# A change to a kernel

A Trainium2 kernel in Tile. Each change is traced through the code before it is run; then its result is given, and at the end why.

## The inputs

From the reference program:

~~~python
D_MODEL = 1024
BATCH = 1
SEQ = 1024
DEPTH = 1
GRID_W = 64
CTX_LEN = 256
N_FOURIER_GROUPS = 4
FOURIER_GROUP_W = 128
FOURIER_W = N_FOURIER_GROUPS * FOURIER_GROUP_W
N_HEADS = 8
QK_NOPE = 64
QK_ROPE = 32
HEAD_QK = QK_NOPE + QK_ROPE
V_DIM = 64
Q_LORA = 256
KV_LORA = 128
MLA_W = N_HEADS * V_DIM
N_BRANCH = 2
D_FF = 4 * D_MODEL
D_IN = FOURIER_W + Q_LORA + KV_LORA + QK_ROPE + N_BRANCH * D_MODEL
ROPE_THETA = 10000.0
Q_BLOCK = 128
EPS = 1e-6
kernel_name = "hybrid_fourier_mla_dit_block"
_drawn_inputs = setup_inputs
def setup_inputs(seed: int = 0) -> dict:
    key = jax.random.key(seed)
    ks = jax.random.split(key, 24)
    D, L = D_MODEL, DEPTH
    def w(k, shape, fan_in, mult=1.0):
        return jax.random.normal(k, shape, jnp.float32) * (mult * fan_in ** -0.5)
    def gain(k, shape):
        return 1.0 + 0.05 * jax.random.normal(k, shape, jnp.float32)
    return {
        "x": jax.random.normal(ks[0], (BATCH, SEQ, D), jnp.float32),
        "c": jax.random.normal(ks[1], (BATCH, D), jnp.float32),
        "ctx": jax.random.normal(ks[2], (BATCH, CTX_LEN, D), jnp.float32),
        "c_ctx": jax.random.normal(ks[3], (D,), jnp.float32),
        "ada_w": w(ks[4], (L, D, 6 * D), D, 0.5),
        "ada_b": 0.02 * jax.random.normal(ks[5], (L, 6 * D), jnp.float32),
        "norm1_g": gain(ks[6], (L, D)),
        "norm2_g": gain(ks[7], (L, D)),
        "w_in": w(ks[8], (L, D, D_IN), D),
        "b_gate": 0.02 * jax.random.normal(ks[9], (L, N_BRANCH * D), jnp.float32),
        "w_fourier": w(ks[10], (L, FOURIER_W, D), FOURIER_W),
        "q_norm_g": gain(ks[11], (L, Q_LORA)),
        "w_qb": w(ks[12], (L, Q_LORA, N_HEADS * HEAD_QK), Q_LORA),
        "kv_norm_g": gain(ks[13], (L, KV_LORA)),
        "w_kvb": w(ks[14], (L, KV_LORA, N_HEADS * (QK_NOPE + V_DIM)), KV_LORA),
        "q_gain": gain(ks[15], (L, HEAD_QK)),
        "k_gain": gain(ks[16], (L, HEAD_QK)),
        "w_mla_o": w(ks[17], (L, MLA_W, D), MLA_W),
        "w_out": w(ks[18], (L, D, D), D),
        "w_up": w(ks[19], (L, D, D_FF), D),
        "w_down": w(ks[20], (L, D_FF, D), D_FF),
    }
def setup_inputs(seed=0):
    import zlib
    import numpy as np
    out = dict(_drawn_inputs(seed))
    spreads = {}
    factors = {'ctx': 8.0,
     'c_ctx': 6.662,
     'norm1_g': 7.972,
     'b_gate': 23.109,
     'q_norm_g': 8.0,
     'w_qb': 3.945,
     'kv_norm_g': 8.0,
     'q_gain': 8.0,
     'k_gain': 8.0,
     'norm2_g': 4.965}
    for name, (base, spread) in spreads.items():
        noise = np.random.default_rng([zlib.crc32(name.encode()), seed]).standard_normal(out[name].shape)
        drawn = base * np.exp(spread * noise) if base else spread * noise
        out[name] = __import__('jax').numpy.asarray(drawn.astype(out[name].dtype))
    for name, factor in factors.items():
        out[name] = (out[name] * factor).astype(out[name].dtype)
    return out
~~~

## The kernel

This version passes the check below.

~~~python
import math
from contextlib import ExitStack, nullcontext
import concourse.bass as bass
import concourse.tile as tile
from concourse import mybir
from concourse._compat import with_exitstack
from concourse.masks import make_identity
F32 = mybir.dt.float32
F32R = mybir.dt.float32r
F16 = mybir.dt.float16
BF16 = mybir.dt.bfloat16
I32 = mybir.dt.int32
AF = mybir.ActivationFunctionType
ALU = mybir.AluOpType
AX = mybir.AxisListType
P = 128
T = 1024
HF = 512
NC_ = 256
KB = 8
NH = 8
EPS = 1e-6
ADAB, N1G, N2G, BG, QNG, KVNG, QG, KG, KN = 0, 48, 56, 64, 80, 82, 83, 84, 85
LN_PS = 14.0 * math.log(2.0)
@with_exitstack
def hybrid_layer_kernel(ctx, tc, xT, ctxT, cvec, cctx, adaw, smalls, w_in4, w_in, w_qb, w_kvk, w_kvv, w_fo, w_f64,
                        w_mo, w_out, w_up, w_dn, tab, cch, sch, cpos, spos, alt, out):
    nc = tc.nc
    cst = ctx.enter_context(tc.tile_pool(name="cst", bufs=1))
    heap = ctx.enter_context(tc.tile_pool(name="heap", bufs=1))
    ps = ctx.enter_context(tc.tile_pool(name="ps", bufs=1, space=bass.MemoryType.PSUM))
    dp = ctx.enter_context(tc.tile_pool(name="dp", bufs=1, space=bass.MemoryType.DRAM))
    cnt = [0]
    def nm(s):
        cnt[0] += 1
        return f"{s}{cnt[0]}"
    def U(shape=(P, HF), dt=F32):
        return heap.tile(list(shape), dt, name=nm("u"), tag="u", bufs=58)
    def Tm(shape=(P, HF), dt=F32):
        return heap.tile(list(shape), dt, name=nm("t"), tag="t", bufs=8)
    def AB(shape, dt=F32):
        return heap.tile(list(shape), dt, name=nm("ab"), tag="ab", bufs=5)
    PB = {"p0": 2, "p1": 2, "p2": 2, "p4": 2}
    CYC = ["p0", "p1", "p2", "p4"]
    cyc = [0]
    def PS(tag=None, shape=(P, HF)):
        if tag is None:
            tag = CYC[cyc[0] % 4]
            cyc[0] += 1
        return ps.tile(list(shape), F32, name=nm("ps"), tag=tag, bufs=PB[tag])
    def D(shape, dt=F32):
        return dp.tile(list(shape), dt, name=nm("d"))
    def f32(ap):
        return ap.bitcast(F32)
    def mm(o, l, r, start, stop):
        return nc.tensor.matmul(o, lhsT=l, rhs=r, start=start, stop=stop)
    def mm3(o, trip, start=True, stop=True):
        n = len(trip)
        m0 = None
        for i, (lh, ll, rh, rl) in enumerate(trip):
            m = mm(o, lh, rh, start and i == 0, False)
            m0 = m0 or m
            mm(o, lh, rl, False, False)
            mm(o, ll, rh, False, stop and i == n - 1)
        return m0.ins
    def tt(o, a, b, op, eng=None):
        (eng or nc.vector).tensor_tensor(out=o, in0=a, in1=b, op=op)
    def stt(o, a, s, b, op0, op1):
        nc.vector.scalar_tensor_tensor(out=o, in0=a, scalar=s, in1=b, op0=op0, op1=op1)
    def act(o, i, f, **k):
        nc.scalar.activation(out=o, in_=i, func=f, **k)
    def split(src, h, l, eng=None):
        act(h, src, AF.Copy)
        tt(l, src, f32(h), ALU.subtract, eng)
    def wsplit(src, rows=P, cols=T, eng=None):
        raw = heap.tile([rows, cols], F32, name=nm("wr"), tag="wr", bufs=2)
        nc.sync.dma_start(out=raw, in_=src)
        h = heap.tile([rows, cols], F32R, name=nm("wh"), tag="wh", bufs=3)
        l = heap.tile([rows, cols], F32R, name=nm("wl"), tag="wl", bufs=3)
        split(raw, h, l, eng)
        return h, l
    def rchain(pin, inv, rows, n, mk):
        v = mk((rows, n))
        nc.vector.tensor_scalar(out=v, in0=pin, scalar1=inv, scalar2=EPS, op0=ALU.mult, op1=ALU.add)
        y = mk((rows, n))
        act(y, v, AF.Abs_reciprocal_sqrt)
        s = mk((rows, n))
        act(s, y, AF.Square)
        stt(v, v, -0.5, s, ALU.mult, ALU.mult)
        stt(s, v, 1.5, y, ALU.add, ALU.mult)
        return s
    sm = cst.tile([P, 86], F32, name="sm")
    nc.sync.dma_start(out=sm, in_=smalls)
    ones = cst.tile([P, P], F32, name="ones")
    nc.vector.memset(ones, 1.0)
    onesr = cst.tile([P, P], F32R, name="onesr")
    act(onesr, ones, AF.Copy)
    ident = cst.tile([P, P], F32, name="ident")
    make_identity(nc, ident)
    adam = cst.tile([P, 48], F32, name="adam")
    adac = cst.tile([P, 16], F32, name="adac")
    ax = cst.tile([P, 8], F32, name="ax")
    ac = cst.tile([P, 8], F32, name="ac")
    ax2 = cst.tile([P, 8], F32, name="ax2")
    g1h = cst.tile([P, 8], F32, name="g1h")
    bg2 = cst.tile([P, 16], F32, name="bg2")
    nc.vector.tensor_scalar_mul(out=bg2, in0=sm[:, BG:BG + 16], scalar1=0.5)
    qgs = cst.tile([P, 1], F32, name="qgs")
    nc.vector.tensor_scalar_mul(out=qgs, in0=sm[:, QG:QG + 1], scalar1=96.0 ** -0.5)
    lnps = cst.tile([P, 1], F32, name="lnps")
    nc.vector.memset(lnps, LN_PS)
    selq = cst.tile([P, 15], F32, name="selq")
    nc.vector.memset(selq, 0.0)
    nc.vector.memset(selq[:, 7:8], 1.0)
    selk = cst.tile([P, 14], F32, name="selk")
    nc.vector.memset(selk, 0.0)
    nc.vector.memset(selk[0:64, 6:7], 1.0)
    nc.vector.memset(selk[64:128, 7:8], 1.0)
    def ada(sil, blk, col, mk="wr"):
        bias = sm[:, ADAB + blk:ADAB + blk + 1]
        if mk == "u":
            for i in range(2):
                raw = U()
                nc.sync.dma_start(out=raw, in_=adaw[blk][:, i * HF:(i + 1) * HF])
                junk = Tm((P, HF), BF16)
                nc.vector.tensor_tensor_reduce(out=junk, in0=raw, in1=sil[i], scale=1.0,
                                               scalar=col if i else bias, op0=ALU.mult, op1=ALU.add, accum_out=col)
            return
        raw = AB((P, T)) if mk == "ab" else heap.tile([P, T], F32, name=nm("wr"), tag="wr", bufs=2)
        nc.sync.dma_start(out=raw, in_=adaw[blk])
        junk = Tm((P, T), BF16)
        nc.vector.tensor_tensor_reduce(out=junk, in0=raw, in1=sil, scale=1.0, scalar=bias,
                                       op0=ALU.mult, op1=ALU.add, accum_out=col)
    def stats_mm(o, sqs):
        for i, s in enumerate(sqs):
            mm(o, ones, s, i == 0, i == len(sqs) - 1)
    def modul(xk, a, R, b, h, l, n=HF, pool=False):
        t = Tm((P, n))
        stt(t, xk, a, R, ALU.mult, ALU.mult)
        if pool:
            act(t, t, AF.Identity, bias=b)
            split(t, h, l, nc.gpsimd)
            return
        act(h, t, AF.Identity, bias=b)
        stt(l, t, b, f32(h), ALU.add, ALU.subtract)
    gate_d = [[D([P, HF]) for _ in range(2)] for _ in range(16)]
    wq_d = [[D([96, HF]) for _ in range(2)] for _ in range(NH)]
    CN = [HF, HF, NC_]
    wk_d = [[D([P, CN[c]]) for c in range(3)] for _ in range(4)]
    kro_d = [D([32, CN[c]]) for c in range(3)]
    rq_d = [D([8, HF]) for _ in range(2)]
    rk_d = [D([8, CN[c]]) for c in range(3)]
    p_d = [D([P, 514]) for _ in range(2)] + [D([4, 514])]
    q_d = [D([P, HF]) for _ in range(2)]
    sil = heap.tile([P, T], F32, name="sil", tag="sil", bufs=1)
    nc.sync.dma_start(out=sil, in_=cvec.broadcast_to([P, T]))
    act(sil, sil, AF.Silu)
    silc = U(), U()
    hxh = [[None, None] for _ in range(KB)]
    hxl = [[None, None] for _ in range(KB)]
    def x_load(half, k):
        x = U()
        nc.sync.dma_start(out=x, in_=xT[k][:, half * HF:(half + 1) * HF])
        return x
    def x_sq(pst, x, j):
        sq = [Tm(), Tm()]
        for i in range(2):
            act(sq[i], x[i], AF.Square)
        tt(sq[0], sq[0], sq[1], ALU.add)
        mm(pst, ones, sq[0], j == 0, j == KB // 2 - 1)
    def hx_make(k, half, pool):
        h, l = U(dt=F32R), U(dt=F32R)
        modul(xs[half][k], ax[:, k:k + 1], R01[half], adam[:, k:k + 1], h, l, pool=pool)
        hxh[k][half], hxl[k][half] = h, l
    def ada1(k):
        ada(sil, 8 + k, adam[:, 8 + k:9 + k], "ab")
        stt(ax[:, k:k + 1], adam[:, 8 + k:9 + k], 1.0, sm[:, N1G + k:N1G + k + 1], ALU.add, ALU.mult)
        ada(sil, k, adam[:, k:k + 1], "ab")
    wk8 = []
    wpair = [None]
    def wk_load(k):
        raw = Tm()
        nc.sync.dma_start(out=raw, in_=w_in4[k])
        if k < 6:
            if k % 2 == 0:
                wpair[0] = (heap.tile([P, 2, HF], F32R, name=nm("wh"), tag="wh", bufs=3),
                            heap.tile([P, 2, HF], F32R, name=nm("wl"), tag="wl", bufs=3))
            h, l = wpair[0][0][:, k % 2], wpair[0][1][:, k % 2]
        else:
            h, l = U(dt=F32R), U(dt=F32R)
        split(raw, h, l, nc.gpsimd)
        wk8.append((h, l))
    xs, R01 = [[], []], []
    for half in range(2):
        pst = PS("p2")
        for j in range(KB // 2):
            xs[half] += [x_load(half, 2 * j), x_load(half, 2 * j + 1)]
            x_sq(pst, xs[half][2 * j:2 * j + 2], j)
            if j == 1 and half == 0:
                for i in range(2):
                    nc.sync.dma_start(out=silc[i], in_=cctx[:, i * HF:(i + 1) * HF].broadcast_to([P, HF]))
                    act(silc[i], silc[i], AF.Silu)
            if j == 3:
                ada1(half)
                wk_load(half)
        R01.append(rchain(pst, 1.0 / T, P, HF, U))
    acc4 = [[PS(t) for t in ("p0", "p1", "p2", "p4")] for _ in range(2)]
    for k in range(KB):
        if k + 2 < KB:
            ada1(k + 2)
            wk_load(k + 2)
        for half in range(2):
            hx_make(k, half, half == 0)
        for b in range(4):
            wh, wl = wk8[k]
            for half in range(2):
                mm3(acc4[half][b], [(wh[:, b * P:(b + 1) * P], wl[:, b * P:(b + 1) * P], hxh[k][half], hxl[k][half])],
                    k == 0, k == KB - 1)
    def wlist(w):
        return [w[0][:, k * P:(k + 1) * P] for k in range(KB)], [w[1][:, k * P:(k + 1) * P] for k in range(KB)]
    def blk_mm(o, w, ah, al):
        wh, wl = w if isinstance(w[0], list) else wlist(w)
        mm3(o, [(wh[k], wl[k], ah[k], al[k]) for k in range(len(ah))])
    hx_h = [[hxh[k][hf] for k in range(KB)] for hf in range(2)]
    hx_l = [[hxl[k][hf] for k in range(KB)] for hf in range(2)]
    kvl_h, kvl_l = [None] * 3, [None] * 3
    ql_h = [[None] * 2, [None] * 2]
    ql_l = [[None] * 2, [None] * 2]
    krsq = [None] * 3
    def copy_out(pt, n, mk):
        raw = mk((P, n))
        act(raw, pt[:, :n], AF.Copy)
        return raw
    def kv_evac(raw, c):
        n = CN[c]
        sq = Tm((P, n))
        act(sq, raw, AF.Square)
        pst = PS("p0")
        mm(pst[:, :n], ones, sq, True, True)
        R = rchain(pst[:, :n], 1.0 / P, P, n, Tm)
        stt(raw, raw, sm[:, KVNG:KVNG + 1], R, ALU.mult, ALU.mult)
        kvl_h[c], kvl_l[c] = U((P, n), F32R), U((P, n), F32R)
        split(raw, kvl_h[c], kvl_l[c])
    def kr_evac(pt, c):
        n = CN[c]
        sq = U((P, n))
        act(sq[64:96], pt[64:96, :n], AF.Square)
        krsq[c] = sq
        o = Tm((P, n))
        if c < 2:
            t2 = Tm((P, n))
            tb = Tm()
            nc.sync.dma_start(out=tb, in_=tab[:, c * HF:(c + 1) * HF])
            stt(o[64:96], pt[64:96, :n], sm[64:96, KG:KG + 1], tb[64:96], ALU.mult, ALU.mult)
            stt(t2[64:96], pt[96:128, :n], sm[96:128, KG:KG + 1], tb[96:128], ALU.mult, ALU.mult)
            tt(o[64:96], o[64:96], t2[64:96], ALU.add)
        else:
            nc.vector.tensor_scalar_mul(out=o[64:96], in0=pt[64:96, :n], scalar1=sm[64:96, KG:KG + 1])
        nc.sync.dma_start(out=kro_d[c], in_=o[64:96])
    def ql_evac(pts, c):
        raws, sqs = pts, []
        for raw in raws:
            sq = Tm()
            act(sq, raw, AF.Square)
            sqs.append(sq)
        pst = PS("p0")
        stats_mm(pst, sqs)
        R = rchain(pst, 1.0 / 256, P, HF, Tm)
        for i in range(2):
            stt(raws[i], raws[i], sm[:, QNG + i:QNG + i + 1], R, ALU.mult, ALU.mult)
            ql_h[c][i], ql_l[c][i] = U(dt=F32R), U(dt=F32R)
            split(raws[i], ql_h[c][i], ql_l[c][i])
    kvr = [copy_out(acc4[c][0], HF, U) for c in range(2)]
    for c in range(2):
        kr_evac(acc4[c][1], c)
    qlr = [[copy_out(p, HF, U) for p in acc4[c][2:4]] for c in range(2)]
    for c in range(2):
        kv_evac(kvr[c], c)
        ql_evac(qlr[c], c)
    ccht = cst.tile([P, 65], F32, name="ccht")
    nc.sync.dma_start(out=ccht, in_=cch)
    scht = cst.tile([P, 64], F32, name="scht")
    nc.sync.dma_start(out=scht, in_=sch)
    Ah, Al = AB((P, 4, 260), F32R), AB((P, 4, 260), F32R)
    Bh, Bl = AB((P, 4, 256), F32R), AB((P, 4, 256), F32R)
    a5 = U((1, 2, 260), F32R)
    gcyc = [0]
    def gtag():
        gcyc[0] += 1
        return ("p0", "p1")[gcyc[0] % 2]
    def f_group(g):
        w = wsplit(w_in[4 + g])
        pts = []
        for hf in (1, 0):
            p = PS(gtag())
            blk_mm(p, w, hx_h[hf], hx_l[hf])
            pts.append(p)
            if hf == 1:
                f1 = Tm()
                act(f1, p, AF.Copy)
        p0 = pts[1]
        fe, fo = Tm(), Tm()
        act(fe[:, 0:1], p0[:, 0:1], AF.Copy)
        nc.gpsimd.memset(fo[:, 0:1], 0.0)
        tt(fe[:, 1:], p0[:, 1:], f1[:, 1:], ALU.add)
        tt(fo[:, 1:], p0[:, 1:], f1[:, 1:], ALU.subtract)
        pa, pb = PS("p2"), PS("p2")
        pav = pa[:, 0:260].rearrange("p (n c) -> p n c", c=65)
        pbv = pb[:, 0:256].rearrange("p (n c) -> p n c", c=64)
        p5 = PS("p1")
        mm(p5[0:1, 0:65], f1[:, 0:1], ccht, True, True)
        for n in range(4):
            mm(pav[:, n], fe[:, n * P:(n + 1) * P], ccht, True, True)
            mm(pbv[:, n], fo[:, n * P:(n + 1) * P], scht, True, True)
        for o, i in ((Ah[:, :, g * 64:(g + 1) * 64], pav[:, :, 0:64]), (Ah[:, :, 256 + g:257 + g], pav[:, :, 64:65]),
                     (Bh[:, :, g * 64:(g + 1) * 64], pbv),
                     (a5[:, 0, g * 64:(g + 1) * 64], p5[0:1, 0:64]), (a5[:, 0, 256 + g:257 + g], p5[0:1, 64:65])):
            act(o, i, AF.Copy)
        for o, i, h in ((Al[:, :, g * 64:(g + 1) * 64], pav[:, :, 0:64], Ah[:, :, g * 64:(g + 1) * 64]),
                        (Al[:, :, 256 + g:257 + g], pav[:, :, 64:65], Ah[:, :, 256 + g:257 + g]),
                        (Bl[:, :, g * 64:(g + 1) * 64], pbv, Bh[:, :, g * 64:(g + 1) * 64]),
                        (a5[:, 1, g * 64:(g + 1) * 64], p5[0:1, 0:64], a5[:, 0, g * 64:(g + 1) * 64]),
                        (a5[:, 1, 256 + g:257 + g], p5[0:1, 64:65], a5[:, 0, 256 + g:257 + g])):
            tt(o, i, f32(h), ALU.subtract)
    def gate_run(ids):
        seq = [(i, hf) for i in ids[:-2] for hf in range(2)] + [(i, hf) for hf in range(2) for i in ids[-2:]]
        ws = {ids[0]: wlist(wsplit(w_in[8 + ids[0]]))}
        for n, (i, hf) in enumerate(seq):
            for j in seq[n + 1:n + 2] + seq[n + 2:n + 3] * (seq[n + 1:n + 2] != [] and seq[n + 1][1] == 1):
                if j[0] not in ws:
                    ws[j[0]] = wlist(wsplit(w_in[8 + j[0]]))
            w = ws[i]
            p = PS("p4")
            for k in range(KB):
                mm3(p, [(w[0][k], w[1][k], hx_h[hf][k], hx_l[hf][k])], k == 0, k == KB - 1)
                if k < KB - 1:
                    yield
            g = heap.tile([P, HF], F32, name=nm("g"), tag="g", bufs=1)
            act(g, p, AF.Tanh, scale=0.5, bias=bg2[:, i:i + 1])
            nc.sync.dma_start(out=gate_d[i][hf], in_=g)
            yield
    def gate(i, after=(None, None)):
        w = wsplit(w_in[8 + i])
        for hf in range(2):
            p = PS("p4")
            with (tc.issue_after(after[hf]) if after[hf] is not None else nullcontext()):
                blk_mm(p, w, hx_h[hf], hx_l[hf])
            g = heap.tile([P, HF], F32, name=nm("g"), tag="g", bufs=1)
            act(g, p, AF.Tanh, scale=0.5, bias=bg2[:, i:i + 1])
            nc.sync.dma_start(out=gate_d[i][hf], in_=g)
    def dft_c():
        th, tl = [], []
        for n in range(4):
            raw = Tm((P, 514))
            nc.sync.dma_start(out=raw, in_=cpos[n])
            h, l = U((P, 514), F32R), U((P, 514), F32R)
            split(raw, h, l)
            th.append(h)
            tl.append(l)
        raw = Tm((1, 514))
        nc.sync.dma_start(out=raw, in_=alt)
        ar = Tm((1, 514), F32R)
        act(ar, raw, AF.Copy)
        for m, (lo, hi) in enumerate(((0, 128), (128, 256), (256, 260))):
            M = hi - lo
            s = Tm((M, 514))
            for c0, c1 in ((0, 258), (258, 514)):
                p = PS("p2")
                o = p[0:M, 0:c1 - c0]
                mm3(o, [(Ah[:, n, lo:hi], Al[:, n, lo:hi], th[n][:, c0:c1], tl[n][:, c0:c1]) for n in range(4)],
                    True, False)
                mm(o, a5[:, 0, lo:hi], ar[:, c0:c1], False, False)
                mm(o, a5[:, 1, lo:hi], ar[:, c0:c1], False, True)
                act(s[:, c0:c1], o, AF.Copy)
            nc.sync.dma_start(out=p_d[m], in_=s)
    def dft_s():
        th, tl = [], []
        for n in range(4):
            raw = Tm()
            nc.sync.dma_start(out=raw, in_=spos[n])
            h, l = U((P, HF), F32R), U((P, HF), F32R)
            split(raw, h, l)
            th.append(h)
            tl.append(l)
        for m in range(2):
            p = PS("p2")
            mm3(p, [(Bh[:, n, m * P:(m + 1) * P], Bl[:, n, m * P:(m + 1) * P], th[n], tl[n]) for n in range(4)])
            s = Tm()
            act(s, p, AF.Copy)
            nc.sync.dma_start(out=q_d[m], in_=s)
    def context():
        for k in range(KB):
            ada(silc, 8 + k, adac[:, 8 + k:9 + k], "u")
            stt(ac[:, k:k + 1], adac[:, 8 + k:9 + k], 1.0, sm[:, N1G + k:N1G + k + 1], ALU.add, ALU.mult)
            ada(silc, k, adac[:, k:k + 1], "u")
            yield
        cr = []
        pst = PS("p0")
        for j in range(4):
            c = U((P, 2, NC_))
            for i in range(2):
                nc.sync.dma_start(out=c[:, i], in_=ctxT[2 * j + i])
            cr.append(c)
            sq = Tm((P, 2, NC_))
            act(sq, c, AF.Square)
            for i in range(2):
                mm(pst[:, :NC_], ones, sq[:, i], j == 0 and i == 0, j == 3 and i == 1)
        R = rchain(pst[:, :NC_], 1.0 / T, P, NC_, Tm)
        yield
        hch, hcl = [], []
        for j in range(4):
            h, l = U((P, 2, NC_), F32R), U((P, 2, NC_), F32R)
            for i in range(2):
                k = 2 * j + i
                modul(cr[j][:, i], ac[:, k:k + 1], R, adac[:, k:k + 1], h[:, i], l[:, i], NC_)
                hch.append(h[:, i])
                hcl.append(l[:, i])
        for b, ev in ((0, kv_evac), (1, kr_evac)):
            w = wsplit(w_in[b])
            p = PS("p2")
            blk_mm(p[:, :NC_], w, hch, hcl)
            ev(copy_out(p, NC_, Tm) if ev is kv_evac else p, 2)
            yield
    VT = [None] * 5
    inv8 = cst.tile([P, 8], F32, name="inv8")
    def kv_prep():
        wv = Tm()
        nc.sync.dma_start(out=wv, in_=w_kvv)
        sq = Tm()
        act(sq, wv, AF.Square, scale=sm[:, KVNG:KVNG + 1])
        s8 = cst.tile([P, 8], F32, name="s8")
        nc.vector.tensor_reduce(out=s8, in_=sq.rearrange("p (h d) -> p h d", d=64), op=ALU.add, axis=AX.X)
        p8 = PS("p0")
        mm(p8[:, 0:8], ones, s8, True, True)
        nc.vector.tensor_scalar(out=s8, in0=p8[:, 0:8], scalar1=float(P), scalar2=1e-30, op0=ALU.mult, op1=ALU.max)
        act(s8, s8, AF.Sqrt)
        nc.vector.tensor_single_scalar(out=inv8.bitcast(I32), in_=s8.bitcast(I32), scalar=0x7F800000,
                                       op=ALU.bitwise_and)
        nc.vector.reciprocal(out=s8, in_=inv8)
        nc.vector.tensor_scalar_mul(out=s8, in0=s8, scalar1=2.0 ** 14)
        nc.vector.tensor_scalar_mul(out=inv8, in0=inv8, scalar1=2.0 ** -14)
        tt(wv.rearrange("p (h d) -> p h d", d=64), wv.rearrange("p (h d) -> p h d", d=64),
           s8.unsqueeze(2).broadcast_to([P, 8, 64]), ALU.mult)
        wvh, wvl = U(dt=F32R), U(dt=F32R)
        split(wv, wvh, wvl)
        wk = Tm()
        nc.sync.dma_start(out=wk, in_=w_kvk)
        wkh, wkl = U(dt=F32R), U(dt=F32R)
        split(wk, wkh, wkl)
        yield
        for j in range(5):
            VT[j] = AB((P, 2, 8, 129), F16)
            nc.gpsimd.memset(VT[j][:, :, :, 64:65], 1.0)
            for i in range(2):
                tb = 2 * j + i
                c, o = tb // 4, (tb % 4) * P
                p = PS("p2")
                mm3(p, [(kvl_h[c][:, o:o + P], kvl_l[c][:, o:o + P], wvh, wvl),])
                pv = p.rearrange("p (h d) -> p h d", d=64)
                act(VT[j][:, i, :, 0:64], pv, AF.Copy)
                tt(VT[j][:, i, :, 65:129], pv, VT[j][:, i, :, 0:64], ALU.subtract)
            yield
        for c in range(3):
            n = CN[c]
            pst = PS("p0")
            mm(pst[0:8, :n], ones[64:96, 0:8], krsq[c][64:96, :], True, False)
            for pr in range(4):
                p = PS("p2")
                mm3(p[:, :n], [(wkh[:, pr * P:(pr + 1) * P], wkl[:, pr * P:(pr + 1) * P], kvl_h[c], kvl_l[c])])
                sq = Tm((P, n))
                act(sq, p[:, :n], AF.Square)
                mm(pst[0:8, :n], selk[:, 6 - 2 * pr:14 - 2 * pr], sq, False, pr == 3)
                w = Tm((P, n))
                act(w, p[:, :n], AF.Copy, scale=sm[:, KN:KN + 1])
                nc.sync.dma_start(out=wk_d[pr][c], in_=w)
                if pr % 2 == 1:
                    yield
            r = rchain(pst[0:8, :n], 1.0 / 96, 8, n, Tm)
            nc.sync.dma_start(out=rk_d[c], in_=r)
    qmarks = []
    def q_prep():
        wqh, wql = [], []
        for i in range(4):
            raw = Tm()
            nc.sync.dma_start(out=raw, in_=w_qb[i])
            h, l = U(dt=F32R), U(dt=F32R)
            split(raw, h, l)
            wqh.append(h)
            wql.append(l)
        yield
        for c in range(2):
            pst = PS("p0")
            tb = Tm()
            nc.sync.dma_start(out=tb, in_=tab[:, c * HF:(c + 1) * HF])
            for h in range(NH):
                p = PS("p2")
                trip = []
                for kb in range(2):
                    o = (h % 2) * 256 + kb * P
                    trip.append((wqh[h // 2][:, o:o + P], wql[h // 2][:, o:o + P], ql_h[c][kb], ql_l[c][kb]))
                qmarks.append(mm3(p, trip))
                sq = Tm()
                act(sq[0:96], p[0:96], AF.Square)
                mm(pst[0:8], selq[0:96, 7 - h:15 - h], sq[0:96], h == 0, h == NH - 1)
                w = Tm()
                stt(w[0:96], p[0:96], qgs[0:96], tb[0:96], ALU.mult, ALU.mult)
                t2 = Tm()
                stt(t2[64:96], p[96:128], qgs[96:128], tb[96:128], ALU.mult, ALU.mult)
                tt(w[64:96], w[64:96], t2[64:96], ALU.add, nc.gpsimd)
                nc.sync.dma_start(out=wq_d[h][c], in_=w[0:96])
                yield
            r = rchain(pst[0:8], 1.0 / 96, 8, HF, Tm)
            nc.sync.dma_start(out=rq_d[c], in_=r)
            yield c
    def ada_rest(b0, b1):
        for blk in range(b0, b1):
            col = adam[:, blk:blk + 1]
            if blk % 3 == 0:
                pr = cst.tile([P, 2], F32, name="pr", bufs=2)
                for i in range(2):
                    raw = U()
                    nc.sync.dma_start(out=raw, in_=adaw[blk][:, i * HF:(i + 1) * HF])
                    tt(raw, raw, sil[:, i * HF:(i + 1) * HF], ALU.mult, nc.gpsimd)
                    act(raw, raw, AF.Copy, accum_out=pr[:, i:i + 1])
                stt(col, pr[:, 0:1], sm[:, ADAB + blk:ADAB + blk + 1], pr[:, 1:2], ALU.add, ALU.add)
            else:
                ada([sil[:, i * HF:(i + 1) * HF] for i in range(2)], blk, col, "u")
            yield
    cx = context()
    for g in range(4):
        f_group(g)
        next(cx)
        next(cx)
    for _ in cx:
        pass
    ag = ada_rest(16, 40)
    dft_c()
    for _ in range(4):
        next(ag)
    dft_s()
    for _ in kv_prep():
        next(ag, None)
    khs = [[U((97, CN[c]), F32R) for c in range(3)] for _ in range(2)]
    kls = [[U((108, 514), F32R) for c in range(3)] for _ in range(2)]
    for a in range(2):
        for c in range(3):
            for o in range(0, CN[c], P):
                act(khs[a][c][96:97, o:o + P], ones[96:97, :], AF.Copy)
    qhs = [[None, None] for _ in range(NH)]
    qls = [[None, None] for _ in range(NH)]
    nid = cst.tile([P, P], F32, name="nid")
    nc.vector.tensor_scalar_mul(out=nid, in0=ident, scalar1=-1.0)
    def khats(h):
        kh, kl = khs[h % 2], kls[h % 2]
        for c in range(3):
            n = CN[c]
            w = Tm((96, n))
            nc.sync.dma_start(out=w[0:64], in_=wk_d[h // 2][c][(h % 2) * 64:(h % 2) * 64 + 64, :])
            nc.sync.dma_start(out=w[64:96], in_=kro_d[c])
            r = Tm((96, n))
            nc.sync.dma_start(out=r, in_=rk_d[c][h:h + 1, :].broadcast_to([96, n]))
            tt(w, w, r, ALU.mult, nc.gpsimd)
            act(kh[c][0:96], w, AF.Copy)
            tt(kl[c][0:96, 0:n], w, f32(kh[c][0:96]), ALU.subtract)
            yield
    def qhats(h, c):
        w = Tm((96, HF))
        nc.sync.dma_start(out=w, in_=wq_d[h][c])
        r = Tm((96, HF))
        nc.sync.dma_start(out=r, in_=rq_d[c][h:h + 1, :].broadcast_to([96, HF]))
        tt(w, w, r, ALU.mult, nc.gpsimd)
        qhs[h][c] = U((97, HF), F32R)
        qls[h][c] = U((96, HF), F32R)
        act(qhs[h][c][0:96], w, AF.Copy)
        tt(qls[h][c], w, f32(qhs[h][c][0:96]), ALU.subtract)
        yield
    def smax(h, c):
        kh = khs[h % 2]
        mx = cst.tile([P, 4, 3], F32, name="mx", bufs=2)
        for qb in range(4):
            for kc in range(3):
                n = CN[kc]
                p = PS("p0")
                mm(p[:, :n], qhs[h][c][0:96, qb * P:(qb + 1) * P], kh[kc][0:96], True, True)
                nc.vector.reduce_max(out=mx[:, qb, kc:kc + 1], in_=p[:, :n], axis=AX.X)
                yield
        m4 = cst.tile([P, 4], F32, name="m4", bufs=2)
        nc.vector.reduce_max(out=m4, in_=mx, axis=AX.X)
        dg = Tm((P, 4, P), F32R)
        tt(dg, nid.unsqueeze(1).broadcast_to([P, 4, P]), m4.unsqueeze(2).broadcast_to([P, 4, P]), ALU.mult)
        p = PS("p0")
        mm(p, onesr, dg.rearrange("p a b -> p (a b)"), True, True)
        act(qhs[h][c][96:97, :], p[96:97, :], AF.Copy)
        yield
    FH = 6
    def prepared():
        for h in range(NH):
            for c in range(2):
                if c == 0:
                    yield from khats(h)
                yield from qhats(h, c)
                yield from smax(h, c)
            if h == FH:
                yield from fmap_prep()
    Ph, Pl, Qh, Ql = [], [], [], []
    def fmap_prep():
        for src, n, hs, ls in ((p_d[0], 514, Ph, Pl), (p_d[1], 514, Ph, Pl), (q_d[0], HF, Qh, Ql),
                               (q_d[1], HF, Qh, Ql)):
            raw = Tm((P, n))
            nc.sync.dma_start(out=raw, in_=src)
            h, l = U((P, n), F32R), U((P, n), F32R)
            split(raw, h, l)
            hs.append(h)
            ls.append(l)
            yield
    def stack(src, n, lo, o):
        raw, h, all_ = Tm((4, n)), Tm((4, n), F32R), Tm((108, n))
        nc.sync.dma_start(out=raw, in_=src)
        for i in range(3):
            if i != lo:
                nc.sync.dma_start(out=all_[96 + 4 * i:100 + 4 * i], in_=src)
        split(raw, h, raw)
        yield
        nc.sync.dma_start(out=all_[96 + 4 * lo:100 + 4 * lo], in_=raw)
        act(o[96:108, 0:n], all_[96:108], AF.Copy)
    P4 = kls[0][2]
    W4 = kls[0][0:2]
    def stacks():
        yield from stack(p_d[2], 514, 1, P4)
        yield
        for i in range(2):
            yield from stack(w_f64[:, i * HF:(i + 1) * HF], HF, 2, W4[i])
            yield
    att = [None, None]
    at_d = [[D([P, HF]) for _ in range(2)] for _ in range(4)]
    attTh = [[None, None] for _ in range(4)]
    attTl = [[None, None] for _ in range(4)]
    ei = [0]
    marks = []
    def score(h, c, kb):
        kh, kl = khs[h % 2], kls[h % 2]
        kc, o = kb // 4, (kb % 4) * P
        p = PS("p1")
        m = mm(p, kh[kc][0:97, o:o + P], qhs[h][c][0:97], True, False)
        if kb in (0, 5):
            marks.append(m.ins)
        mm(p, kh[kc][0:96, o:o + P], qls[h][c], False, False)
        mm(p, kl[kc][0:96, o:o + P], qhs[h][c][0:96], False, True)
        p32 = Tm()
        act(p32, p, AF.Exp, bias=lnps)
        pp = heap.tile([P, 2, HF], F16, name=nm("pp"), tag="pp", bufs=5)
        i = ei[0]
        ei[0] += 1
        if i % 4 == 0:
            nc.vector.tensor_copy(out=pp[:, 0], in_=p32)
        else:
            act(pp[:, 0], p, AF.Exp, bias=lnps)
        tt(pp[:, 1], p32, pp[:, 0], ALU.subtract, nc.vector if i % 3 == 0 else nc.gpsimd)
        return pp
    pvs = {}
    def weigh(h, c, kb, pp, lo):
        if kb == 0 and not lo:
            pvs[h, c] = [PS("p2", (P, 2, 256)) for _ in range(2)]
        for qb in range(4):
            o_ = pvs[h, c][qb // 2][:, qb % 2]
            v = VT[kb // 2][:, kb % 2, h]
            if lo:
                mm(o_[:, 0:65], pp[:, 1, qb * P:(qb + 1) * P], v[:, 0:65], False, kb == 9 and qb % 2 == 1)
            else:
                mm(o_[:, 0:129], pp[:, 0, qb * P:(qb + 1) * P], v, kb == 0 and qb % 2 == 0, False)
        if not (lo and kb == 9):
            return
        pv = pvs.pop((h, c))
        if h % 2 == 0:
            att[c] = U((P, 4, P))
        for j in range(2):
            rs = cst.tile([P, 2, 1], F32, name="rs", bufs=2)
            nc.vector.reciprocal(out=rs, in_=pv[j][:, :, 64:65])
            nc.vector.tensor_scalar_mul(out=rs, in0=rs, scalar1=inv8[:, h:h + 1])
            o12 = Tm((P, 2, 2, 64))
            o1, o2 = o12[:, 0], o12[:, 1]
            tt(o2, pv[j][:, :, 65:129], rs.broadcast_to([P, 2, 64]), ALU.mult)
            tt(o1, pv[j][:, :, 0:64], rs.broadcast_to([P, 2, 64]), ALU.mult)
            tt(att[c][:, 2 * j:2 * j + 2, (h % 2) * 64:(h % 2) * 64 + 64], o1, o2, ALU.add,
               nc.vector if h == NH - 1 else nc.gpsimd)
        if h % 2 == 1:
            att_tr(h // 2, c)
    def att_tr(cb, c):
        p = PS("p0")
        for qb in range(4):
            nc.tensor.transpose(out=p[:, qb * P:(qb + 1) * P], in_=att[c][:, qb, :], identity=ident)
        if cb == 3:
            attTh[cb][c], attTl[cb][c] = U(dt=F32R), U(dt=F32R)
            split(p, attTh[cb][c], attTl[cb][c])
            return
        o = Tm()
        nc.vector.tensor_copy(out=o, in_=p)
        nc.sync.dma_start(out=at_d[cb][c], in_=o)
    side = prepared()
    done = [0]
    def advance(n):
        while done[0] < n:
            done[0] += 1
            next(side, None)
    NB, NQ = 5, 4
    GS, GE = 0, 134
    c_ = 0
    st = stacks()
    for i, m in enumerate(q_prep()):
        if i % 2 == 1:
            next(st, None)
        if m == 0:
            c_ = i
        if i % 2 == 0:
            next(ag, None)
        if c_ and i > c_ + 1:
            advance((i - c_ - 1) * 2)
    advance(17)
    wf = [None] * 4
    def wf_load(dp_):
        raw = heap.tile([P, 2, 512], F32, name=nm("wr"), tag="wr", bufs=2)
        nc.sync.dma_start(out=raw, in_=w_fo[dp_].rearrange("p (a c) -> p a c", a=2))
        weh = heap.tile([P, 2, 512], F32R, name=nm("wh"), tag="wh", bufs=3)
        wel = heap.tile([P, 2, 512], F32R, name=nm("wl"), tag="wl", bufs=3)
        for i, op in enumerate((ALU.add, ALU.subtract)):
            s = Tm()
            tt(s, raw[:, 0], raw[:, 1], op, nc.gpsimd)
            split(s, weh[:, i], wel[:, i])
        wf[dp_] = weh, wel
    yfs = [None] * KB
    def fmap_run():
        wf_load(0)
        for d in range(KB):
            weh, wel = wf[d // 2]
            w0 = (d % 2) * 256
            if d % 2 == 0 and d < 6:
                wf_load(d // 2 + 1)
            us = Tm((P, 514))
            for c0, c1 in ((0, 258), (258, 514)):
                p = PS("p4")
                o = p[:, 0:c1 - c0]
                for m in range(2):
                    mm3(o, [(weh[:, 0, w0 + m * P:w0 + (m + 1) * P], wel[:, 0, w0 + m * P:w0 + (m + 1) * P],
                             Ph[m][:, c0:c1], Pl[m][:, c0:c1])], m == 0, False)
                    yield
                mm(o, W4[d // 4][96:108, (d % 4) * P:(d % 4 + 1) * P], P4[96:108, c0:c1], False, True)
                act(us[:, c0:c1], o, AF.Copy)
                yield
            pvv = PS("p4")
            for m in range(2):
                mm3(pvv, [(weh[:, 1, w0 + m * P:w0 + (m + 1) * P], wel[:, 1, w0 + m * P:w0 + (m + 1) * P],
                           Qh[m], Ql[m])], m == 0, m == 1)
                if m == 0:
                    yield
            vs = Tm()
            act(vs, pvv, AF.Copy)
            yf = [U(), U()]
            tt(yf[0], us[:, 0:512], pvv, ALU.subtract)
            tt(yf[1][:, 1:], us[:, 1:512], vs[:, 1:], ALU.add, nc.gpsimd)
            nc.vector.tensor_copy(out=yf[1][:, 0:1], in_=us[:, 512:513])
            for c in range(2):
                tf = Tm()
                nc.sync.dma_start(out=tf, in_=gate_d[d][c])
                stt(yf[c], tf, 1.0, yf[c], ALU.add, ALU.mult)
            yfs[d] = yf
            yield
    qm = [qmarks[min(15, 4 * i // 2)] for i in range(2 * NQ)]
    gm = [None] * (2 * NB) + qm
    for i in range(NB + NQ):
        gate(i, gm[2 * i:2 * i + 2])
    gates = gate_run(list(range(NB + NQ, 16)))
    ngate = (16 - NB - NQ) * 16
    gdone = 0
    fm = fmap_run()
    FS, FE = 136, 186
    fdone = 0
    steps = [(h, c, kb) for h in range(NH) for c in range(2) for kb in range(10)]
    pps = {}
    LH, LL = 1, 2
    for n in range(len(steps) + LL):
        if n < len(steps):
            pps[n] = score(*steps[n])
        while gdone < ngate and gdone * (GE - GS) < (n + 1 - GS) * ngate:
            gdone += 1
            next(gates, None)
        while fdone < 64 and fdone * (FE - FS) < (n + 1 - FS) * 64:
            fdone += 1
            next(fm, None)
        if LH <= n < len(steps) + LH:
            weigh(*steps[n - LH], pps[n - LH], False)
        if n >= LL:
            weigh(*steps[n - LL], pps.pop(n - LL), True)
        advance(17 + (32 * (n + 1) + 19) // 20 + min(8, n + 1))
    for _ in side:
        pass
    atn = 0
    def at_load():
        nonlocal atn
        cb, c = atn // 2, atn % 2
        atn += 1
        raw = U()
        nc.sync.dma_start(out=raw, in_=at_d[cb][c])
        attTh[cb][c], attTl[cb][c] = U(dt=F32R), U(dt=F32R)
        split(raw, attTh[cb][c], attTl[cb][c])
    for _ in ag:
        pass
    stt(ax2, adam[:, 32:40], 1.0, sm[:, N2G:N2G + 8], ALU.add, ALU.mult)
    nc.vector.tensor_scalar_mul(out=g1h, in0=adam[:, 16:24], scalar1=0.5)
    for i, _ in enumerate(fm):
        if i % 3 == 2 and atn < 6:
            at_load()
    while atn < 6:
        at_load()
    yh = [[None, None] for _ in range(KB)]
    yl = [[None, None] for _ in range(KB)]
    for d in range(KB):
        if d % 2 == 0:
            wo = wsplit(w_mo[d // 2])
        w0 = (d % 2) * 512
        for c in range(2):
            tf = yfs[d][c]
            ta = Tm()
            nc.sync.dma_start(out=ta, in_=gate_d[8 + d][c])
            pa = PS()
            mm3(pa, [(wo[0][:, w0 + kb * P:w0 + (kb + 1) * P], wo[1][:, w0 + kb * P:w0 + (kb + 1) * P],
                      attTh[kb][c], attTl[kb][c]) for kb in range(4)])
            stt(ta, ta, 1.0, pa, ALU.add, ALU.mult)
            tt(tf, tf, ta, ALU.add)
            yh[d][c], yl[d][c] = U(dt=F32R), U(dt=F32R)
            split(tf, yh[d][c], yl[d][c])
    x1 = [[None, None] for _ in range(KB)]
    h2h = [[None] * KB, [None] * KB]
    h2l = [[None] * KB, [None] * KB]
    def out_proj(c):
        ss = AB((P, HF))
        for d in range(KB):
            w = wsplit(w_out[d])
            p = PS()
            blk_mm(p, w, [yh[k][c] for k in range(KB)], [yl[k][c] for k in range(KB)])
            xr = Tm()
            nc.sync.dma_start(out=xr, in_=xT[d][:, c * HF:(c + 1) * HF])
            x1[d][c] = U()
            stt(x1[d][c], p, g1h[:, d:d + 1], xr, ALU.mult, ALU.add)
            if d == 0:
                act(ss, x1[d][c], AF.Square)
            else:
                sq = Tm()
                act(sq, x1[d][c], AF.Square)
                tt(ss, ss, sq, ALU.add, nc.gpsimd if d < 6 else nc.vector)
        pst = PS()
        mm(pst, ones, ss, True, True)
        R = rchain(pst, 1.0 / T, P, HF, lambda s: AB(s))
        return R
    def h2_make(c, R):
        for k in range(KB):
            h, l = U(dt=F32R), U(dt=F32R)
            modul(x1[k][c], ax2[:, k:k + 1], R, adam[:, 24 + k:25 + k], h, l)
            h2h[c][k], h2l[c][k] = h, l
    for c in range(2):
        R = out_proj(c)
        h2_make(c, R)
    for _ in ada_rest(40, 48):
        pass
    CH = 4
    for f0 in range(0, 32, CH):
        hh = [[None, None] for _ in range(CH)]
        hl = [None] * CH
        for f in range(CH):
            w = wsplit(w_up[f0 + f])
            hl[f] = AB((P, 2, HF), F32R)
            for c in range(2):
                p = PS()
                blk_mm(p, w, h2h[c], h2l[c])
                r = Tm()
                act(r, p, AF.Relu)
                s = Tm()
                tt(s, r, r, ALU.mult)
                hh[f][c] = U(dt=F32R)
                split(s, hh[f][c], hl[f][:, c])
        for dq in range(4):
            w = wsplit(w_dn[f0 // CH * 4 + dq])
            for dd in range(2):
                d = 2 * dq + dd
                for c in range(2):
                    p = PS()
                    mm3(p, [(w[0][:, f * 256 + dd * P:f * 256 + (dd + 1) * P],
                             w[1][:, f * 256 + dd * P:f * 256 + (dd + 1) * P], hh[f][c], hl[f][:, c])
                            for f in range(CH)])
                    stt(x1[d][c], p, adam[:, 40 + d:41 + d], x1[d][c], ALU.mult, ALU.add)
                    if f0 == 32 - CH:
                        nc.sync.dma_start(out=out[d][:, c * HF:(c + 1) * HF], in_=x1[d][c])
def _layout(i):
    import numpy as np
    f = np.float32
    a = {k: np.asarray(v) for k, v in i.items()}
    perm = np.concatenate([np.arange(513), np.arange(1023, 512, -1)])
    rot = np.concatenate([np.arange(8, 16), np.arange(0, 8), np.arange(24, 32), np.arange(16, 24)])
    sign = np.repeat(np.array([-1.0, 1.0, -1.0, 1.0]), 8)
    o = {}
    o["xT"] = a["x"][0].T[:, perm].reshape(8, 128, 1024)
    o["ctxT"] = a["ctx"][0].T.reshape(8, 128, 256)
    o["cvec"] = a["c"].reshape(1, 1024)
    o["cctx"] = a["c_ctx"].reshape(1, 1024)
    o["adaw"] = a["ada_w"][0].T.reshape(48, 128, 1024)
    def cols(v):
        return v.reshape(-1, 128).T
    def gcol(g):
        return np.concatenate([g, g[64:][rot]]).reshape(128, 1)
    o["smalls"] = np.concatenate([
        cols(a["ada_b"][0]), cols(a["norm1_g"][0]), cols(a["norm2_g"][0]), cols(a["b_gate"][0]),
        cols(a["q_norm_g"][0]), cols(a["kv_norm_g"][0]), gcol(a["q_gain"][0]), gcol(a["k_gain"][0]),
        np.concatenate([a["k_gain"][0][:64]] * 2).reshape(128, 1)], axis=1)
    w = a["w_in"][0]
    kr = w[:, 896:928]
    blocks = [w[:, 768:896], np.concatenate([np.zeros((1024, 64), f), kr, kr[:, rot]], axis=1), w[:, 512:640],
              w[:, 640:768]] + [w[:, 128 * g:128 * g + 128] for g in range(4)] + \
             [w[:, 928 + 128 * g:1056 + 128 * g] for g in range(16)]
    def tiles(bl):
        return np.stack([b.reshape(-1, 128, b.shape[1]).transpose(1, 0, 2).reshape(128, -1) for b in bl])
    o["w_in"] = tiles(blocks)
    o["w_in4"] = o["w_in"][:4].reshape(4, 128, 8, 128).transpose(2, 1, 0, 3).reshape(8, 128, 512)
    q = a["w_qb"][0].reshape(256, 8, 96)
    q = np.concatenate([q, q[:, :, 64:][:, :, rot]], axis=2)
    q = q.reshape(2, 128, 4, 2, 128).transpose(2, 1, 3, 0, 4)
    o["w_qb"] = q.reshape(4, 128, 512)
    kvb = a["w_kvb"][0].reshape(128, 8, 128)
    o["w_kvk"] = kvb[:, :, :64].reshape(128, 512)
    o["w_kvv"] = kvb[:, :, 64:].reshape(128, 512)
    wf = a["w_fourier"][0].reshape(4, 128, 1024)
    wa = wf[:, :64].reshape(256, 1024)
    wb = np.concatenate([np.zeros((4, 1, 1024), f), wf[:, :64:-1]], axis=1).reshape(256, 1024)
    ab = np.stack([wa, wb]).reshape(2, 2, 128, 4, 2, 128)
    o["w_fo"] = ab.transpose(3, 2, 0, 4, 1, 5).reshape(4, 128, 1024)
    o["w_f64"] = wf[:, 64]
    mo = a["w_mla_o"][0].reshape(4, 128, 4, 2, 128)
    o["w_mo"] = mo.transpose(2, 1, 3, 0, 4).reshape(4, 128, 1024)
    o["w_out"] = tiles([a["w_out"][0][:, 128 * d:128 * d + 128] for d in range(8)])
    o["w_up"] = tiles([a["w_up"][0][:, 128 * d:128 * d + 128] for d in range(32)])
    dn = a["w_down"][0].reshape(8, 4, 128, 4, 256)
    o["w_dn"] = dn.transpose(0, 3, 2, 1, 4).reshape(32, 128, 1024)
    row = np.repeat(np.arange(16, dtype=f), 64)
    col = np.tile(np.arange(64, dtype=f), 16)
    fr = (f(10000.0) ** (-np.arange(8, dtype=f) / f(8))).astype(f)
    ar, acl = row[:, None] * fr[None], col[:, None] * fr[None]
    ang = np.concatenate([ar, ar, acl, acl], axis=1).astype(np.float64)
    o["tab"] = np.concatenate([np.ones((64, 1024)), np.cos(ang).T, np.sin(ang).T * sign[:, None]])[:, perm].astype(f)
    c = np.arange(128)
    s = 1.0 / math.sqrt(1024 * 128)
    o["cch"] = (np.cos(2 * np.pi * ((c[:, None] * np.arange(65)) % 128) / 128) * s).astype(f)
    o["sch"] = (np.sin(2 * np.pi * ((c[:, None] * np.arange(64)) % 128) / 128) * s).astype(f)
    n = np.arange(512)
    cp = np.zeros((512, 514))
    cp[:, :513] = np.cos(2 * np.pi * ((n[:, None] * np.arange(513)) % 1024) / 1024)
    o["cpos"] = cp.astype(f).reshape(4, 128, 514)
    o["spos"] = np.sin(2 * np.pi * ((n[:, None] * n) % 1024) / 1024).astype(f).reshape(4, 128, 512)
    al = np.zeros((1, 514), f)
    al[0, :513] = 1.0 - 2.0 * (np.arange(513) % 2)
    o["alt"] = al
    return {k: np.ascontiguousarray(v) for k, v in o.items()}, perm
_NAMES = ["xT", "ctxT", "cvec", "cctx", "adaw", "smalls", "w_in4", "w_in", "w_qb", "w_kvk", "w_kvv", "w_fo", "w_f64", "w_mo",
          "w_out", "w_up", "w_dn", "tab", "cch", "sch", "cpos", "spos", "alt"]
def kernel(**inputs):
    import numpy as _np
    import concourse.bacc as _bacc
    import concourse.tile as _tile
    from concourse import mybir as _mybir
    from concourse.bass_utils import run_bass_kernel_spmd as _run
    laid, perm = _layout(inputs)
    nc = _bacc.Bacc("TRN2", target_bir_lowering=False, num_devices=1)
    arrays, args = {}, []
    for name in _NAMES:
        a = laid[name]
        arrays[f"in_{name}_dram"] = a
        args.append(nc.dram_tensor(f"in_{name}_dram", a.shape, _mybir.dt.from_np(a.dtype), kind="ExternalInput").ap())
    args.append(nc.dram_tensor("out_0_dram", (8, 128, 1024), _mybir.dt.float32, kind="ExternalOutput").ap())
    with _tile.TileContext(nc) as tc:
        hybrid_layer_kernel(tc, *args)
    r = _run(nc, [arrays], core_ids=[0])
    got = _np.asarray(r.results[0]["out_0_dram"]).reshape(1024, 1024)
    res = _np.empty((1, 1024, 1024), got.dtype)
    res[0, perm] = got.T
    return res
~~~

## The check

Each version is built for the chip and then run in the instruction-level simulator with its race detector on. The run must end, and the outputs must be finite and agree with the reference within bounds. A version can fail by a data race, a semaphore race, a deadlock, NaN or inf, wrong values, a read of memory that it has not written, or a refusal by the build. The simulator fills memory that was never written with NaN and refuses most reads of bytes that still belong to an earlier tile. Tile gives a tile its slot at its first write; tiles of one tag take their slots in the order in which the code first writes them, while other ready work may be reordered; a deadlock over slots is found when the kernel is built.

## Change 1, to the kernel above

~~~diff
--- before.py
+++ after.py
@@ -777,20 +777,21 @@
     steps = [(h, c, kb) for h in range(NH) for c in range(2) for kb in range(10)]
     pps = {}
     LH, LL = 1, 2
-    for n in range(len(steps) + LL):
-        if n < len(steps):
-            pps[n] = score(*steps[n])
-        while gdone < ngate and gdone * (GE - GS) < (n + 1 - GS) * ngate:
-            gdone += 1
-            next(gates, None)
-        while fdone < 64 and fdone * (FE - FS) < (n + 1 - FS) * 64:
-            fdone += 1
-            next(fm, None)
-        if LH <= n < len(steps) + LH:
-            weigh(*steps[n - LH], pps[n - LH], False)
-        if n >= LL:
-            weigh(*steps[n - LL], pps.pop(n - LL), True)
-        advance(17 + (32 * (n + 1) + 19) // 20 + min(8, n + 1))
+    with tc.manual_schedule(engines={mybir.EngineType.PE,mybir.EngineType.SP}):
+        for n in range(len(steps) + LL):
+            if n < len(steps):
+                pps[n] = score(*steps[n])
+            while gdone < ngate and gdone * (GE - GS) < (n + 1 - GS) * ngate:
+                gdone += 1
+                next(gates, None)
+            while fdone < 64 and fdone * (FE - FS) < (n + 1 - FS) * 64:
+                fdone += 1
+                next(fm, None)
+            if LH <= n < len(steps) + LH:
+                weigh(*steps[n - LH], pps[n - LH], False)
+            if n >= LL:
+                weigh(*steps[n - LL], pps.pop(n - LL), True)
+            advance(17 + (32 * (n + 1) + 19) // 20 + min(8, n + 1))
     for _ in side:
         pass
     atn = 0
~~~

### Trace

1. The diff has one hunk. It wraps the 162-trip attention loop in `with tc.manual_schedule(engines={mybir.EngineType.PE,mybir.EngineType.SP}):` and indents the body by one level. No tile, shape, tag, bound, index or operand changes. What is touched is the order of TensorE and SyncE instructions traced inside the block. These are the matmuls and transposes of `score`, `weigh`, `smax`, `att_tr`, `gate_run` and `fmap_run`, plus every `nc.sync.dma_start` traced inside the block. The PSUM tags in play are `p0`, `p1`, `p2` and `p4`, with two buffers each; the SBUF tags include `wr`, `wh`, `wl`, `t`, `u`, `g` and `pp`.

2. Names. `mybir` comes from `from concourse import mybir`, so `mybir.EngineType` is looked up on an imported module. The body of `manual_schedule` is not printed. Its name and its `engines` argument indicate that the named engines take their instructions in the order of the code, where the scheduler previously chose by priority among ready work. The remaining steps take that reading. The question becomes whether the code order on PE and SP is itself executable with the given buffer counts.

3. Loop bounds. `steps` has 8*2*10 = 160 entries and `LL = 2`, so n runs from 0 to 161. Each trip traces `score(n)`, gate work, fmap work, the high `weigh` of step n-1, the low `weigh` of step n-2, and then `advance`.

4. Gate weights, tag `wh`/`wl` with 3 buffers. `gate_run` receives ids 9..15. At (9,0) it loads 10 through the `seq[n + 2:n + 3]` term, so 9 and 10 are live. At (13,0) it loads 14; at (14,0) it loads 15 through `seq[n + 1:n + 2]`. At most two pairs are live in code order, against 3 buffers. Would a code-ordered PE stall here? A weight's last matmul precedes the first write of the third later weight, so this closes.

5. Fourier weights on the same tags. The 112th gate advance needs 111*134 = 14874 < (n+1)*112, so n+1 = 133. The first fmap advance needs 0 < (n+1-136)*64, so n = 136. The two generators do not overlap. `wf_load(0)`, then `wf_load(1)` at d = 0, keeps two pairs live; `wf_load(2)` comes at d = 2, after the last matmul that uses pair 0. This closes with one buffer spare.

6. Tag `p1`, 2 buffers. `score` writes three matmuls into one tile, then `act(p32, p, AF.Exp, bias=lnps)` and possibly a second read of `p` follow in the same call. No PE instruction further on is needed to free it. Tag `p4` is used by gates and later by fmap; each tile is filled by consecutive advances of one generator and evacuated before that generator requests another. With gates finished before fmap starts, at most one accumulation is open. Tag `p0` in `smax` is filled by one matmul and drained by `reduce_max` or, for the last tile of a call, by `act`; the transposes of `att_tr` are drained by the copy or split in the same call. All three close.

7. Tag `p2`, `PB = {"p0": 2, "p1": 2, "p2": 2, "p4": 2}`. `weigh` takes `pvs[h, c] = [PS("p2", (P, 2, 256)) for _ in range(2)]` when `kb == 0 and not lo`. Each tile is 2*256*4 = 2048 bytes per partition, one bank, so one (h, c) pair occupies both buffers. Does the pair of one (h, c) end before the next begins in code order?

8. First trips. n = 0 traces only `score(0)`. n = 1 traces `weigh(0,0,0,..., False)`, which takes both `p2` buffers for (0,0). n = 2 traces the high part of step 1, then the low part of step 0. n = 10 traces the high part of step 9 and the low part of step 8. The (0,0) pair is still open, because its low part for kb = 9 is missing.

9. Trip n = 11. The high call comes first: `if LH <= n < len(steps) + LH: weigh(*steps[n - LH], pps[n - LH], False)` with n - 1 = 10, which is (0, 1, 0). It requests two new `p2` tiles and its first matmul is `mm(o_[:, 0:129], pp[:, 0, ...], v, kb == 0 and qb % 2 == 0, False)`. Only afterwards comes `if n >= LL: weigh(*steps[n - LL], pps.pop(n - LL), True)` with n - 2 = 9, which is (0, 0, 9). That call still writes the old pair with `mm(o_[:, 0:65], ...)` for qb 0..3, and then reads it with `nc.vector.reciprocal(out=rs, in_=pv[j][:, :, 64:65])` and the two `tt` multiplies before the pair is dropped.

10. Can the old pair be released earlier? A tile's release depends on all of its accessors, and these include the four low matmuls of step 9 and the VectorE reads behind them. Both old tiles are touched: qb 0 and 1 use `pvs[h, c][0]`, qb 2 and 3 use `[1]`. Neither buffer is free when the high matmul of step 10 reaches the head of PE.

11. In the version before the change the same trace order exists. The high matmuls of step 10 have no slot, so the scheduler may issue the ready low matmuls of step 9 first. They write an already allocated tile, so the tag's first-write order is not disturbed. VectorE then drains the pair and the new pair gets its slots. That freedom on PE is what the passing code rests on.

12. With PE held to code order the chain is closed. The high matmul of step 10 waits for a `p2` slot; the slot waits for the VectorE reads of (0,0); those wait for the low matmuls of step 9; and those stand behind the high matmul of step 10 on PE. VectorE, ScalarE and GpSimd being free to reorder does not help, because both ends lie on PE. The Trainium skill's PSUM page gives 8 banks per partition, and the four tags already use 4*2 = 8, so no ninth bank can take the new pair.

13. Is another trip different? The same crossing occurs at each n = 10k + 1, for example n = 81 (high of step 80, low of step 79) and n = 151. For n = 161 only the low part of step 159 remains and nothing crosses. The first crossing at n = 11 suffices.

14. SP order, briefly. Loads in `khats` read `wk_d`, `kro_d` and `rk_d`, whose stores are traced earlier. A gate store `nc.sync.dma_start(out=gate_d[i][hf], in_=g)` waits for a Tanh of matmuls traced before it. No separate SP cycle appears from these lines, and none is needed.

15. Weighing. No operand, address or value is altered, so a race, NaN or wrong value has no source here. The fault met first is the slot cycle on `p2` at n = 11, certain if the block keeps PE in code order. A slot cycle of this kind is found while the kernel is built. The remaining doubt is the unprinted body of `manual_schedule`. The forecast is a deadlock.

Verdict before the run: it deadlocks (chance of passing: 6 in 100).

### Result

The version deadlocked.

~~~text
DeadlockException: Deadlock detected!
Tile ps904_3465 (needed by I-3467, InstMatmult from kernel.py::56) is waiting for a slot of tag 'p2' of pool 'ps' (bufs=2); all of that tag's slots are held by ps840_3171, ps841_3172.
If the tiles on a line above must be live at the same time, raise bufs= for their tag or give some of them another tag.
  line 977, in kernel: with _tile.TileContext(nc) as tc:
~~~

## Trying a fix

Step 9 found it, and step 12 closes the cycle: ps904_3465, needed by I-3467, would be a tile of the new `p2` pair, and ps840_3171 and ps841_3172 the old pair in bufs=2. A repair must trace the low `weigh` before the high one on each trip.

~~~diff
--- before.py
+++ after.py
@@ -788,8 +788,8 @@
                 fdone += 1
                 next(fm, None)
+            if n >= LL:
+                weigh(*steps[n - LL], pps.pop(n - LL), True)
             if LH <= n < len(steps) + LH:
                 weigh(*steps[n - LH], pps[n - LH], False)
-            if n >= LL:
-                weigh(*steps[n - LL], pps.pop(n - LL), True)
             advance(17 + (32 * (n + 1) + 19) // 20 + min(8, n + 1))
     for _ in side:
~~~

At n = 11 the low matmuls of step 9 and the reads that free both `p2` tiles now precede the request of step 10. Within a pair, high kb = 0 still starts the accumulation and low kb = 9 still ends it; only the order of additions shifts. `pp` holds three of five buffers, and `u` stays under 58 by count. The remaining risk is a hidden cycle on `t` or in SP order, which code order appears to satisfy. Chance of passing: 85 in 100.

The patched version passed the check.

The pass confirms that, with PE and SP both held, the swapped calls leave no slot cycle; the patched version was not run on a chip. The patch cures the fault. "A repair must trace the low `weigh` before the high one on each trip" is too strong: only n = 11, 21, ..., 151 cross. On other trips the swap gives up issuing the high part ahead of the low part. No other place needed mending.

## Why change 1 failed

The rule is Tile's: a slot frees only after all accessors of its tile, and the message shows it at work. `tc.manual_schedule` with `mybir.EngineType.PE` adds that PE keeps the code order. In the first kernel the same crossing stood; the scheduler's freedom to issue the ready low matmuls first protected it.

On a chip. The build stops while the instructions are being ordered, so no program exists and nothing reaches a chip.

The trace in hindsight. Steps 9, 10 and 12 decided it, and they hold: the high part of step 10 ahead of the low part of step 9 on PE, with both `p2` buffers taken. The message confirms the tag, the count of two and that a matmul waits; its line is the shared helper `mm`, so it does not name the step. Steps 2, 12 and 15 rested on the unprinted body of `manual_schedule`; the failure and the pass after a swap of two calls both fit the reading that it holds PE to code order. Step 14's "No separate SP cycle appears" rested on two examples; the patched version keeps SP in the engine set and passes, so no SP cycle stands there. The same pass bears out steps 4 to 6: with PE held, the other tags build without a deadlock. Step 8's "n = 0 traces only `score(0)`" is false: that trip also advances `gates` once and the `prepared` generator three times. It traces no `weigh`, so the crossing at n = 11 is untouched. The trace named no second fault, and none showed.

To carry over. When a change pins an engine to code order, check for each tag with all buffers in use that every instruction on that engine which the freeing of the needed slot waits for, whether it touches the old tile or only feeds an instruction that does, is written before the first that needs that slot, above all where a software pipeline crosses a group boundary.
